# A change to a kernel

A Trainium2 kernel in raw Bass. Each change is traced through the code before it is run; then its result is given, and at the end why.

## The inputs

From the reference program:

~~~python
D_MODEL = 1024
BATCH = 1
SEQ = 1024
DEPTH = 1
MEM_LEN = 256
EPS = 1e-6
SB_HEADS = 16
SB_HEAD_DIM = 64
SB_WIDTH = SB_HEADS * SB_HEAD_DIM
SB_BLOCK = 128
SSD_EXPAND = 2
SSD_INNER = SSD_EXPAND * D_MODEL
SSD_HEAD_DIM = 64
SSD_HEADS = SSD_INNER // SSD_HEAD_DIM
SSD_GROUPS = 4
SSD_HEADS_PER_GROUP = SSD_HEADS // SSD_GROUPS
SSD_STATE = 128
SSD_CONV = 4
SSD_CHUNK = 128
SSD_CONV_DIM = SSD_INNER + 2 * SSD_GROUPS * SSD_STATE
MEM_HEADS = 4
MEM_HEAD_DIM = 256
MEM_WIDTH = MEM_HEADS * MEM_HEAD_DIM
N_BRANCHES = 3
D_FF = 4 * D_MODEL
IN_SIZES = (3 * SB_WIDTH, SSD_INNER, SSD_CONV_DIM, SSD_HEADS, MEM_WIDTH, N_BRANCHES * D_MODEL)
D_IN_PROJ = int(sum(IN_SIZES))
SPLIT_POINTS = tuple(int(v) for v in np.cumsum(IN_SIZES)[:-1])
kernel_name = "hybrid_gated_stickbreak_ssd_memxattn_block"
_drawn_inputs = setup_inputs
def setup_inputs(seed: int = 0) -> dict:
    key = jax.random.key(seed)
    ks = jax.random.split(key, 24)
    nrm = jax.random.normal
    f32 = jnp.float32
    def gain(k, n):
        return 1.0 + 0.05 * nrm(k, (DEPTH, n), f32)
    dt0 = jnp.exp(jax.random.uniform(ks[6], (DEPTH, SSD_HEADS), f32, minval=np.log(1e-3), maxval=np.log(1e-1)))
    dt_bias = dt0 + jnp.log(-jnp.expm1(-dt0))
    return {
        "x": nrm(ks[0], (BATCH, SEQ, D_MODEL), f32),
        "mem": nrm(ks[1], (BATCH, MEM_LEN, D_MODEL), f32),
        "norm_mix_pre": gain(ks[2], D_MODEL),
        "w_in": nrm(ks[3], (DEPTH, D_MODEL, D_IN_PROJ), f32) * D_MODEL ** -0.5,
        "conv_w": nrm(ks[4], (DEPTH, SSD_CONV, SSD_CONV_DIM), f32) * SSD_CONV ** -0.5,
        "conv_b": 0.02 * nrm(ks[5], (DEPTH, SSD_CONV_DIM), f32),
        "dt_bias": dt_bias,
        "a_log": jnp.log(jax.random.uniform(ks[7], (DEPTH, SSD_HEADS), f32, minval=1.0, maxval=16.0)),
        "d_skip": 1.0 + 0.1 * nrm(ks[8], (DEPTH, SSD_HEADS), f32),
        "ssd_norm": gain(ks[9], SSD_INNER),
        "norm_mem": gain(ks[10], D_MODEL),
        "w_mem_kv": nrm(ks[11], (DEPTH, D_MODEL, 2 * MEM_WIDTH), f32) * D_MODEL ** -0.5,
        "w_sb_out": nrm(ks[12], (DEPTH, SB_WIDTH, D_MODEL), f32) * SB_WIDTH ** -0.5,
        "w_ssd_out": nrm(ks[13], (DEPTH, SSD_INNER, D_MODEL), f32) * SSD_INNER ** -0.5,
        "w_mem_out": nrm(ks[14], (DEPTH, MEM_WIDTH, D_MODEL), f32) * MEM_WIDTH ** -0.5,
        "w_o": nrm(ks[15], (DEPTH, D_MODEL, D_MODEL), f32) * D_MODEL ** -0.5,
        "norm_mix_post": gain(ks[16], D_MODEL),
        "norm_mlp_pre": gain(ks[17], D_MODEL),
        "w_up": nrm(ks[18], (DEPTH, D_MODEL, D_FF), f32) * D_MODEL ** -0.5,
        "w_down": nrm(ks[19], (DEPTH, D_FF, D_MODEL), f32) * D_FF ** -0.5,
        "norm_mlp_post": gain(ks[20], D_MODEL),
    }
def setup_inputs(seed=0):
    import zlib
    import numpy as np
    out = dict(_drawn_inputs(seed))
    spreads = {}
    factors = {'conv_b': 16.615, 'norm_mem': 8.0, 'd_skip': 7.632, 'ssd_norm': 8.0}
    for name, (base, spread) in spreads.items():
        noise = np.random.default_rng([zlib.crc32(name.encode()), seed]).standard_normal(out[name].shape)
        drawn = base * np.exp(spread * noise) if base else spread * noise
        out[name] = __import__('jax').numpy.asarray(drawn.astype(out[name].dtype))
    for name, factor in factors.items():
        out[name] = (out[name] * factor).astype(out[name].dtype)
    return out
~~~

## The kernel

This version passes the check below. Parts that the changes do not touch are left out, as marked.

~~~python
from contextlib import ExitStack, contextmanager
from dataclasses import dataclass
from typing import Any
import concourse.bass as bass
from concourse import mybir
F32 = mybir.dt.float32
F32R = mybir.dt.float32r
ALU = mybir.AluOpType
ACT = mybir.ActivationFunctionType
AX_X = mybir.AxisListType.X
P = 128
D = 1024
KB = D // P
S = 1024
TB = S // P
# ... lines 16 to 175 left out
def front(nc, ctx, a, proj, qk, kv, decay, table, dt_out, xh, xl, consts):
# ... lines 177 to 327 left out
    def tensor(pe):
        def turn(i):
            pe.wait_ge(normed, i + 1)
            if i >= 2:
                pe.wait_ge(gained, i - 1)
            for k in range(KB):
                last = nc.tensor.transpose(turned[i % 2][:, k * P:(k + 1) * P], u[:, i % 2, k * P:(k + 1) * P],
                                           consts["ident"][:])
            last.then_inc(turned_done, 1)
# ... lines 337 to 354 left out
        for i in range(3):
            turn(i)
        for i in range(TB // 2):
            for n in range(2):
# ... lines 359 to 365 left out
                if 2 * i + n + 3 < TILES:
                    turn(2 * i + n + 3)
# ... lines 368 to 464 left out
    def vector(dve):
# ... lines 466 to 473 left out
        def scale_turned(i):
            dve.wait_ge(turned_done, i + 1)
            if i >= 2:
                dve.wait_ge(u_split, i - 1)
                dve.wait_ge(u_hi, i - 1)
            which = 0 if i < TB else 1
            nc.vector.tensor_tensor(by_block(scaled[:, i % 2]), by_block(turned[i % 2]),
                                    gains[:, which][:, :, None].broadcast_to([P, KB, P]), ALU.mult).then_inc(gained, 1)
# ... lines 482 to 486 left out
        for i in range(TILES + 2):
            if i < TILES:
                invert(i)
            if 0 < i <= TILES:
                scale_turned(i - 1)
# ... lines 492 to 528 left out
def stick_breaking(nc, ctx, before, w_in, conv_w, conv_b, proj, qk, y, uh, ul, consts):
# ... lines 530 to 662 left out
    def tensor(pe):
        def turn(u):
            kind, n, j0, cnt = units[u]
            if kind == "v" and u == at_event[n * STEPS + V_AT][0]:
                pe.wait_ge(v_loaded, 16 * (n + 1))
            if u == 0:
                pe.wait_ge(before.hi_out[1], Z0 // 2)
            if u >= 2:
                pe.wait_ge(lo_done, u - 1)
            for j in range(j0, j0 + cnt):
                if kind == "v":
                    src = v_raw[:, j * P:(j + 1) * P]
                else:
                    c = j - (TB - 1 - n % TB)
                    src = beta[:, n % 3, c * P:(c + 1) * P]
                last = nc.tensor.transpose(ps_t[:, u % 2, (j - j0) * P:(j - j0 + 1) * P], src, consts["ident"][:])
            last.then_inc(turned, 1)
# ... lines 680 to 729 left out
        for i in range(EVENTS):
# ... lines 731 to 742 left out
            for u in at_event[i]:
                turn(u)
# ... lines 745 to 1357 left out
def merge_branches(nc, ctx, w_out, proj, kv, y, squares, ssd_gain, merged, consts):
# ... lines 1359 to 1392 left out
    multiplied, summed = sem("mult"), sem("summed")
# ... lines 1394 to 1529 left out
    def tensor(pe):
# ... lines 1531 to 1565 left out
        def turn(u, j):
            c = u * STEPS + j
            pe.wait_ge(prob_done, c + 1)
            if c:
                pe.wait_ge(pt_split, c)
            for m in range(MB):
                last = nc.tensor.transpose(ps_t[:, m * P:(m + 1) * P], prob[:, m * P:(m + 1) * P], consts["ident"][:])
            last.then_inc(turned, 1)
# ... lines 1574 to 1598 left out
        for slot in range(SLOTS):
            u, j = memory_step(slot)
            if u is not None:
                if u and j < 2:
                    weigh_values(u - 1, j)
                if u < UNITS:
                    if j:
                        turn(u, j - 1)
# ... lines 1607 to 1623 left out
    def scalar(act, early):
# ... lines 1625 to 1649 left out
        def round_v(h):
            act.wait_ge(v_turned, h + 1)
            if h:
                act.wait_ge(y_mm, 4 * h)
            nc.scalar.activation(vh[:], ps_y[:].rearrange("p (m d) -> p m d", m=MB), ACT.Copy).then_inc(v_hi, 1)
# ... lines 1655 to 1681 left out
        for slot in range(SLOTS):
# ... lines 1683 to 1692 left out
            if u is not None:
                if u and j < 2:
                    evacuate(u - 1, j)
                if u < UNITS:
# ... lines 1697 to 1700 left out
                    if j == 3 and u % 2 == 0:
                        round_v(u // 2)
# ... lines 1703 to 1713 left out
    def vector(dve, early):
        def normalize(kk):
            g = (kk - KB) // GB
            dve.wait_ge(y_loaded[kk % RAW], 16 * (kk // RAW + 1))
            dve.wait_ge(g_inverted, 2 * g + 2)
            nc.vector.scalar_tensor_tensor(raw[:, kk % RAW], raw[:, kk % RAW], gain[:, kk - KB:kk - KB + 1],
                                           rstd[:, g % 2], ALU.mult, ALU.mult).then_inc(y_normed, 1)
# ... lines 1721 to 1739 left out
        def rest_of_v(h):
            dve.wait_ge(v_hi, h + 1)
            nc.vector.tensor_tensor(vl[:], ps_y[:].rearrange("p (m d) -> p m d", m=MB), vh[:].bitcast(F32),
                                    ALU.subtract).then_inc(v_split, 1)
# ... lines 1744 to 1770 left out
        for slot in range(SLOTS + 1):
# ... lines 1772 to 1782 left out
            if u is not None and u < UNITS:
# ... lines 1784 to 1789 left out
                if j == 3 and u % 2 == 0:
                    rest_of_v(u // 2)
# ... lines 1792 to 1795 left out
            for kk in range(KB, 3 * KB):
                if slot == norm_slot(kk):
                    normalize(kk)
# ... lines 1799 to 1808 left out
def mix_and_mlp(nc, ctx, merge, merged, w_o, x, mix_gain, mlp_gain, w_up, w_down, closing_gain, h, f_kept, dst, consts):
# ... lines 1810 to 1815 left out
    BACK, SUMS = 5, 4
    S1, S2, S3, A22, S4 = range(BACK)
# ... lines 1818 to 1880 left out
    t1_made, t1_hi, t1_split, t2_made, t2_hi, t2_split = (
# ... lines 1882 to 1925 left out
    def sync(sp):
# ... lines 1927 to 1931 left out
        def raw_free(n):
# ... lines 1933 to 1936 left out
            elif (n - RAW) % 2:
                sp.wait_ge(summed_up, 4 * ((n - RAW) // 2 + 1))
                sp.wait_ge(back_split[A22], (n - RAW) // 2 + 1)
# ... lines 1940 to 1956 left out
        def load_f(n):
            b, cols = n % N_UP, (FIRST_COLS, LAST_COLS)[n // N_UP]
            if n < SUMS:
                for which in (S1, S2, S3, S4):
# ... lines 1961 to 1978 left out
            if 1 <= t <= RAW:
                load_item(t - 1)
        load_item(3)
        for c in range(PAIRS):
            for n in (2 * c + 4, 2 * c + 5):
                load_item(n)
            if c == PAIRS - 1:
                for n in range(2):
                    load_f(n)
            store_lower(c)
            store_upper(c)
        for n in range(2, SUMS):
            load_f(n)
        sp.wait_ge(p_done[3], PAIRS)
        sp.wait_ge(h_stored, 16 * TB)
        for n in range(N_DOWN):
            if n + RAW < N_DOWN:
                if N_UP + n + RAW >= N_UP + 4:
                    load_item(N_UP + n + RAW)
            if n + SUMS < N_DOWN:
                load_f(n + SUMS)
            if n == 8:
                sp.dma_start(closing, closing_gain).then_inc(gains_loaded, 16)
            if 8 <= n < 8 + TB:
                sp.dma_start(h_tiles[:, n - 8], h[columns(n - 8), :]).then_inc(h_back, 16)
            for t in range(TB // 2):
                if n == N_UP + 12 + 5 * t:
                    sp.wait_ge(finished, t + 1)
                    sp.dma_start(dst[columns(t), :], out_tiles[:, t]).then_inc(stored, 16)
        for t in range(TB // 2, TB):
            if t == TB - 1:
                sp.wait_ge(last_added, 1)
            else:
                sp.wait_ge(finished, t + 1)
            sp.dma_start(dst[columns(t), :], out_tiles[:, t]).then_inc(stored, 16)
        sp.wait_ge(stored, 16 * TB)
    def gpsimd(pool):
        def minus(out, x, y):
            return nc.gpsimd.tensor_tensor(out, x, y, ALU.subtract)
        def first_sums(t):
            j = t - TB // 2
            pool.wait_ge(gained, t + 1)
            pool.wait_ge(v_split, TB // 2)
            pool.wait_ge(m_split, M_AT[t, 0] + 1)
            v = by_block(turned_scaled)
            t1 = T1_raw[:, :, columns(j)]
            minus(t1, v[:, 0:Q], B11[0][:, :, columns(j)].bitcast(F32)).then_inc(t1_half, 1)
            pool.wait_ge(t1_half, j + 1)
            minus(t1, t1, B11[1][:, :, columns(j)].bitcast(F32)).then_inc(t1_made, 1)
            pool.wait_ge(t1_made, j + 1)
            if j >= 2:
                pool.wait_ge(t2_split, j - 1)
                pool.wait_ge(t3_half, j - 1)
                pool.wait_ge(t4_half, j - 1)
            minus(by_token(t2_raw[j % 2]), v[:, Q:KB], t1).then_inc(t2_made, 1)
        def third_sums(t):
            j = t - TB // 2
            pool.wait_ge(mixed, TB)
            pool.wait_ge(t2_made, j + 1)
            t3 = T3_raw[:, :, columns(j)]
# ... lines 2039 to 2045 stand in the diff
            if c == 0:
                pool.wait_ge(m_scaled, TB)
            else:
                pool.wait_ge(back_split[S1], c)
            nc.gpsimd.tensor_tensor(sums[0], quarter_of(lower, 0), quarter_of(lower, 1), ALU.add).then_inc(summed_up, 1)
            pool.wait_ge(summed_up, 4 * c + 1)
# ... lines 2052 to 2057 stand in the diff
                pool.wait_ge(back_split[S3], c)
            minus(sums[2], quarter_of(upper, 0), quarter_of(lower, 0)).then_inc(summed_up, 1)
            pool.wait_ge(summed_up, 4 * c + 3)
            if c:
                pool.wait_ge(back_split[S4], c)
            minus(sums[3], quarter_of(upper, 1), sums[1]).then_inc(summed_up, 1)
        first_sums(4)
# ... lines 2065 to 2077 stand in the diff
            nc.gpsimd.tensor_tensor(out_tiles[:, t], out_tiles[:, t], h_tiles[:, t], ALU.add).then_inc(finished, 1)
    def tensor(pe):
        def products(t, k):
            for n in range(2):
                cols = slice(n * HALF, (n + 1) * HALF)
                for j, (l, r) in enumerate(split3((mh, wh), (ml, wl))):
                    last = nc.tensor.matmul(mix[t % T_SLOTS][:, cols], l[:, t % T_SLOTS, k], r[k][:, cols],
                                            start=(k == 0 and j == 0), stop=(k == KB - 1 and j == 2))
            return last
        def turn(t):
            pe.wait_ge(normed, t + 1)
            if t:
                pe.wait_ge(gained, t)
            for k in range(KB):
                last = nc.tensor.transpose(turned[:, k * P:(k + 1) * P], u[:, t % 2, k * P:(k + 1) * P],
                                           consts["ident"][:])
            last.then_inc(turned_done, 1)
        for k in range(KB):
            pe.wait_ge(o_split, k + 1)
            for t in range(2):
                if k in (FIRST.start, SECOND.start, THIRD.start):
                    pe.wait_ge(m_split, M_AT[t, k] + 1)
                last = products(t, k)
                if k == KB - 1:
                    last.then_inc(mixed, 1)
        for t in range(2, TB):
            pe.wait_ge(m_split, M_AT[t, 0] + 1)
            if t >= T_SLOTS:
                pe.wait_ge(m_scaled, t - T_SLOTS + 1)
            for k in range(KB):
                if k == KB // 2 and t >= 3:
                    turn(t - 2)
                last = products(t, k)
            last.then_inc(mixed, 1)
            if t == 2:
                turn(0)
        def product(p, c, factor, moving):
            for k in range(Q):
                for j, (l, r) in enumerate(split3(*zip(factor, moving))):
                    done = nc.tensor.matmul(bank(p, c), l[:, k * P:(k + 1) * P], r[:, k],
                                            start=(k == 0 and j == 0), stop=(k == Q - 1 and j == 2))
            done.then_inc(p_done[p], 1)
        def front(c, k_half):
            flat, cols = "p k n -> p (k n)", slice(k_half * HALF, (k_half + 1) * HALF)
            return tuple(x[:, up_slot(c)].rearrange(flat)[:, cols] for x in (mh, ml))
        def factor(which):
            return back_hi[which], back_lo[which]
        def p1(c):
            pe.wait_ge(front_split, c + 1)
            if c >= 2:
                pe.wait_ge(c12_made, c - 1)
            product(1, c, front(c, 0), B11)
        def p5(c):
            pe.wait_ge(back_split[S1], c + 1)
            if c:
                pe.wait_ge(p1_copied, c)
            product(5, c, factor(S1), T1)
        def p2(c):
            if c >= 2:
                pe.wait_ge(c22_made, c)
                pe.wait_ge(u4_made, c)
            product(2, c, front(c, 1), B21)
        def p6(c):
            pe.wait_ge(back_split[S2], c + 1)
            if c:
                pe.wait_ge(c11_made, c)
            product(6, c, factor(S2), T2)
        def p7(c):
            pe.wait_ge(back_split[S3], c + 1)
            if c == 1:
                pe.wait_ge(c11_made, 2)
            if c:
                pe.wait_ge(u2_made, c)
            product(7, c, factor(S3), T3)
        def p4(c):
            pe.wait_ge(back_split[A22], c + 1)
            if c == 1:
                pe.wait_ge(c22_made, 1)
                pe.wait_ge(u4_made, 1)
            if c:
                pe.wait_ge(u3_made, c)
            product(4, c, factor(A22), T4)
        def p3(c):
            pe.wait_ge(back_split[S4], c + 1)
            if c == 0:
                pe.wait_ge(p1_copied, 1)
            if c:
                pe.wait_ge(c21_made, c)
            product(3, c, factor(S4), B22)
        pe.wait_ge(v_split, TB // 2)
        pe.wait_ge(m_scaled, TB - 2)
        p1(0)
        p1(1)
# ... lines 2171 to 2178 stand in the diff
            if c >= 2:
                p1(c)
            if c == 0:
                pe.wait_ge(t1_split, TB // 2)
            p5(c)
            if c >= 2:
                p2(c)
            if c == 0:
                pe.wait_ge(t2_split, TB // 2)
            p6(c)
            if c == 0:
                pe.wait_ge(t3_split, TB // 2)
            p7(c)
            if c == 0:
                pe.wait_ge(t4_split, TB // 2)
            p4(c)
            if c == 0:
                pe.wait_ge(v_split, TB)
            p3(c)
        def down(n, t, first, last):
            local = t % (TB // 2)
            pe.wait_ge(dn_split, n + 1)
            pe.wait_ge(f_split, n + 1)
            slot = up_slot(PAIRS + n)
            dn = tuple(x[:, slot].rearrange("p k n -> p (k n)") for x in (mh, ml))
            for hf in range(2):
                cols = slice(hf * HALF, (hf + 1) * HALF)
                for j, (l, r) in enumerate(split3((back_hi[n % BACK], dn[0]), (back_lo[n % BACK], dn[1]))):
                    done = nc.tensor.matmul(acc[:, DOWN_PS[local], cols], l[:, columns(local)], r[:, cols],
                                            start=(first and j == 0), stop=(last and j == 2))
            return done
        pe.wait_ge(c12_made, PAIRS - 1)
        pe.wait_ge(p1_copied, PAIRS)
        for n in range(N_DOWN - GROUPED):
            for local in range(TB // 2):
                t = (n // N_UP) * TB // 2 + local
                if n == 0 and local == 1:
                    pe.wait_ge(c11_made, PAIRS)
                    pe.wait_ge(c22_made, PAIRS)
                    pe.wait_ge(u4_made, PAIRS)
                if n == 0 and local == 2:
                    pe.wait_ge(u2_made, PAIRS)
                    pe.wait_ge(u3_made, PAIRS)
                if n == 0 and local == 3:
                    pe.wait_ge(c21_made, PAIRS)
                    pe.wait_ge(c12_made, PAIRS)
                if n == N_UP:
                    pe.wait_ge(emptied[local % 2], local // 2 + 1)
                done = down(n, t, n % N_UP == 0, n % N_UP == N_UP - 1)
                if n == N_UP - 1:
                    done.then_inc(part_done, 1)
            if n != N_UP - 1:
                done.then_inc(block_used, 1)
        for t in range(TB // 2, TB):
            for n in range(N_DOWN - GROUPED, N_DOWN):
                done = down(n, t, False, n == N_DOWN - 1)
            done.then_inc(part_done, 1)
    def round_m(act, n):
        t, ks = M_PIECES[n]
        act.wait_ge(merge.summed, N_Y - 2 * KB + ks.stop)
# ... lines 2239 to 2258 left out
    def scalar(act):
# ... lines 2260 to 2273 left out
        def round_v(t):
            act.wait_ge(gained, t + 1)
            ks = slice(0 if t < TB // 2 else Q, KB)
            nc.scalar.activation(vh[:, ks, columns(t)], by_block(turned_scaled)[:, ks], ACT.Copy).then_inc(v_hi, 1)
        def round_t1(t):
            j = t - TB // 2
            act.wait_ge(t1_made, j + 1)
            nc.scalar.activation(T1[0][:, :, columns(j)], T1_raw[:, :, columns(j)], ACT.Copy).then_inc(t1_hi, 1)
        def round_t2(t):
            j = t - TB // 2
            act.wait_ge(t2_made, j + 1)
            act.wait_ge(mixed, TB)
            nc.scalar.activation(T2[0][:, :, columns(j)], by_token(t2_raw[j % 2]), ACT.Copy).then_inc(t2_hi, 1)
        def round_t3(t):
            j = t - TB // 2
            act.wait_ge(t3_made, j + 1)
            nc.scalar.activation(T3[0][:, :, columns(j)], T3_raw[:, :, columns(j)], ACT.Copy).then_inc(t3_hi, 1)
        def round_t4(t):
            j = t - TB // 2
            act.wait_ge(t4_made, j + 1)
            nc.scalar.activation(T4[0][:, :, columns(j)], T4_raw[:, :, columns(j)], ACT.Copy).then_inc(t4_hi, 1)
# ... lines 2295 to 2303 left out
        def source(which, c):
            return quarter_of(2 * c + 1, 1) if which == A22 else sums[{S1: 0, S2: 1, S3: 2, S4: 3}[which]]
        def round_back(which, c):
            if which == A22:
                act.wait_ge(w_loaded[raw_slot(2 * c + 1)], 16 * raw_loads(2 * c + 1))
            else:
                act.wait_ge(summed_up, 4 * c + {S1: 1, S2: 2, S3: 3, S4: 4}[which])
            if c:
                act.wait_ge(p_done[{S1: 5, S2: 6, S3: 7, A22: 4, S4: 3}[which]], c)
            elif which == A22:
                act.wait_ge(t2_made, TB // 2)
                act.wait_ge(v_split, TB)
            elif which == S4:
                act.wait_ge(turned_done, TB)
            else:
                act.wait_ge(h_stored, 16 * TB)
                act.wait_ge(normed, {S1: 6, S2: 7, S3: 8}[which])
            nc.scalar.activation(back_hi[which], source(which, c), ACT.Copy).then_inc(back_hi_done[which], 1)
        def copy_p1(c):
            act.wait_ge(p_done[1], c + 1)
            if c >= 2:
                act.wait_ge(u2_made, c - 1)
                act.wait_ge(c11_made, c - 1)
            nc.scalar.activation(p1_kept[c % 2], bank(1, c), ACT.Copy).then_inc(p1_copied, 1)
        def round_block(n):
            item = N_UP + n
            act.wait_ge(w_loaded[raw_slot(item)], 16 * raw_loads(item))
            if n < T_SLOTS:
                act.wait_ge(p_done[2], PAIRS - T_SLOTS + n + 1)
            else:
                act.wait_ge(block_used, n - T_SLOTS + 1 - (n - T_SLOTS >= N_UP - 1))
                if n - T_SLOTS == N_UP - 1:
                    act.wait_ge(part_done, TB // 2)
            nc.scalar.activation(mh[:, up_slot(PAIRS + n)].rearrange("p k n -> p (k n)"), raw[:, raw_slot(item)],
                                 ACT.Copy).then_inc(dn_hi, 1)
        def round_f(n):
            act.wait_ge(f_loaded[n % SUMS], 16 * (n // SUMS + 1))
            if n < BACK:
                act.wait_ge(p_done[(5, 6, 7, 4, 3)[n]], PAIRS)
            else:
                act.wait_ge(block_used, n - BACK + 1 - (n - BACK >= N_UP - 1))
                if n - BACK == N_UP - 1:
                    act.wait_ge(part_done, TB // 2)
            nc.scalar.activation(back_hi[n % BACK], f_raw(n), ACT.Copy).then_inc(f_hi, 1)
        def empty(local):
            act.wait_ge(part_done, local + 1)
            nc.scalar.activation(out_tiles[:, local], acc[:, DOWN_PS[local]], ACT.Copy).then_inc(emptied[0], 1)
        def root_of_out(t):
            if t < TB // 2:
                act.wait_ge(emptied[t % 2], t // 2 + 1)
                result = out_tiles[:, t]
            else:
                act.wait_ge(part_done, t + 1)
                result = acc[:, DOWN_PS[t - TB // 2]]
            if t:
                act.wait_ge(summed, t)
            else:
                for x in range(4):
                    act.wait_ge(f_stored[x], 16 * N_UP // 4)
            nc.scalar.activation(closing_square, result, ACT.Square, accum_out=stats[:, 0, t:t + 1]).then_inc(summed, 1)
            act.wait_ge(summed, t + 1)
            nc.scalar.activation(stats[:, 1, t:t + 1], stats[:, 0, t:t + 1], ACT.Sqrt, scale=1.0 / D,
                                 bias=consts["eps"][:]).then_inc(rooted, 1)
        for k in range(4, 6):
            round_w(act, k)
        for n in range(4, 6):
            round_m(act, n)
        for k in range(6, KB):
            round_w(act, k)
        round_m(act, M_AT[2, 0])
        root_of_mix(0)
        round_m(act, M_AT[3, 0])
        root_of_h(0)
        root_of_mix(1)
        root_of_h(1)
        round_v(0)
        for t in range(3, TB):
            root_of_mix(t - 1)
            if t + 1 < TB:
                round_m(act, M_AT[t + 1, 0])
            root_of_h(t - 1)
            round_v(t - 2)
            if t - 2 >= TB // 2:
                round_t1(t - 2)
# ... lines 2388 to 2415 stand in the diff
            if c >= 2:
                copy_p1(c)
            if c + 2 < PAIRS:
                round_front(c + 2)
            if c + 2 >= PAIRS:
                round_block(c + 2 - PAIRS)
            for which in (S1, S2, S3, A22, S4):
                if more:
                    round_back(which, c + 1)
                elif which in (S1, S2):
                    round_f(which)
        round_block(2)
        for n in range(2, N_DOWN):
            round_f(n)
            if n + 1 < N_DOWN and n >= 2:
                round_block(n + 1)
            if n == N_UP:
                empty(0)
                empty(2)
            for t in range(TB // 2):
                if n == N_UP + 6 + 5 * t:
                    root_of_out(t)
        for t in range(TB // 2, TB):
            root_of_out(t)
    def rest_of_m(dve, n):
        t, ks = M_PIECES[n]
        dve.wait_ge(m_hi, n + 1)
        nc.vector.tensor_tensor(ml[:, t % T_SLOTS, ks], merged[:, ks, columns(t)], mh[:, t % T_SLOTS, ks].bitcast(F32),
                                ALU.subtract).then_inc(m_split, 1)
    def rest_of_w(dve, k):
        dve.wait_ge(o_hi, k + 1)
        nc.vector.tensor_tensor(wl[k], raw[:, k % RAW], wh[k].bitcast(F32), ALU.subtract).then_inc(o_split, 1)
    def early_rests(dve, slot):
        if slot == 56:
            for k in range(3):
                rest_of_w(dve, k)
        if slot == 58:
            for n in range(0, 2):
                rest_of_m(dve, n)
        if slot == 61:
            rest_of_w(dve, 3)
        if slot == 64:
            for n in range(2, 4):
                rest_of_m(dve, n)
    def vector(dve):
        def add_to_x(t):
            dve.wait_ge(m_rooted, t + 1)
            nc.vector.reciprocal(m_stats[:, 2, t:t + 1], m_stats[:, 1, t:t + 1]).then_inc(m_inverted, 1)
            dve.wait_ge(m_inverted, t + 1)
            if t:
                dve.wait_ge(h_added, t)
            nc.vector.scalar_tensor_tensor(scaled, mix[t % T_SLOTS], m_stats[:, 2, t:t + 1], gain,
                                           ALU.mult, ALU.mult).then_inc(m_scaled, 1)
            dve.wait_ge(m_scaled, t + 1)
            dve.wait_ge(tile_loaded[t % T_SLOTS], 16 * (t // T_SLOTS + 1))
            nc.vector.tensor_tensor(tile[:, t % T_SLOTS], tile[:, t % T_SLOTS], scaled, ALU.add).then_inc(h_added, 1)
        def normalize(t):
            dve.wait_ge(h_rooted, t + 1)
            nc.vector.reciprocal(m_stats[:, 5, t:t + 1], m_stats[:, 4, t:t + 1]).then_inc(h_inverted, 1)
            dve.wait_ge(h_inverted, t + 1)
            if t >= 2:
                dve.wait_ge(turned_done, t - 1)
            nc.vector.tensor_scalar(u[:, t % 2], tile[:, t % T_SLOTS], m_stats[:, 5, t:t + 1], None,
                                    ALU.mult).then_inc(normed, 1)
        def scale_turned(t):
            dve.wait_ge(turned_done, t + 1)
            if t:
                dve.wait_ge(v_split, t)
            nc.vector.tensor_tensor(by_block(turned_scaled), by_block(turned),
                                    gains[:, :, None].broadcast_to([P, KB, P]), ALU.mult).then_inc(gained, 1)
        def rest_of_v(t):
            dve.wait_ge(v_hi, t + 1)
            ks = slice(0 if t < TB // 2 else Q, KB)
            nc.vector.tensor_tensor(vl[:, ks, columns(t)], by_block(turned_scaled)[:, ks],
                                    vh[:, ks, columns(t)].bitcast(F32), ALU.subtract).then_inc(v_split, 1)
        def rest_in_place(pair, plain_sum, j):
            hi, lo = (x[:, :, columns(j)] for x in pair)
            return nc.vector.tensor_tensor(lo, plain_sum[:, :, columns(j)], hi.bitcast(F32), ALU.subtract)
        def rest_of_t1(t):
            j = t - TB // 2
            dve.wait_ge(t1_hi, j + 1)
            dve.wait_ge(t2_made, j + 1)
            rest_in_place(T1, T1_raw, j).then_inc(t1_split, 1)
        def rest_of_t2(t):
            j = t - TB // 2
            dve.wait_ge(t2_hi, j + 1)
            nc.vector.tensor_tensor(T2[1][:, :, columns(j)], by_token(t2_raw[j % 2]),
                                    T2[0][:, :, columns(j)].bitcast(F32), ALU.subtract).then_inc(t2_split, 1)
        def rest_of_t3(t):
            j = t - TB // 2
            dve.wait_ge(t3_hi, j + 1)
            rest_in_place(T3, T3_raw, j).then_inc(t3_split, 1)
        def fourth_sums(t):
            j = t - TB // 2
            dve.wait_ge(mixed, TB)
            dve.wait_ge(t2_made, j + 1)
            t4 = T4_raw[:, :, columns(j)]
            nc.vector.tensor_tensor(t4, by_token(t2_raw[j % 2]), B21[0][:, :, columns(j)].bitcast(F32),
                                    ALU.subtract).then_inc(t4_half, 1)
            dve.wait_ge(t4_half, j + 1)
            nc.vector.tensor_tensor(t4, t4, B21[1][:, :, columns(j)].bitcast(F32), ALU.subtract).then_inc(t4_made, 1)
        def rest_of_t4(t):
            j = t - TB // 2
            dve.wait_ge(t4_hi, j + 1)
            rest_in_place(T4, T4_raw, j).then_inc(t4_split, 1)
        def rest_of_front(c):
            dve.wait_ge(front_hi, c + 1)
            hi, lo = (x[:, up_slot(c)].rearrange("p k n -> p (k n)") for x in (mh, ml))
            nc.vector.tensor_tensor(lo, raw[:, raw_slot(2 * c)], hi.bitcast(F32), ALU.subtract).then_inc(front_split, 1)
        def rest_of_back(which, c):
            dve.wait_ge(back_hi_done[which], c + 1)
            x = quarter_of(2 * c + 1, 1) if which == A22 else sums[{S1: 0, S2: 1, S3: 2, S4: 3}[which]]
            if which == S2:
                dve.wait_ge(summed_up, 4 * c + 4)
            nc.vector.tensor_tensor(back_lo[which], x, back_hi[which].bitcast(F32),
                                    ALU.subtract).then_inc(back_split[which], 1)
        def f_half(b, cols):
            return f_tiles[b % 4][:, cols]
        def squared_relu(b, cols, x):
            return nc.vector.scalar_tensor_tensor(f_half(b, cols), x, 0.0, x, ALU.max, ALU.mult)
        def slot_free(b):
            if b >= 4:
                dve.wait_ge(f_stored[b % 4], 16 * (b // 4))
        def c11(c):
            dve.wait_ge(p_done[2], c + 1)
            dve.wait_ge(p1_copied, c + 1)
            slot_free(2 * c)
            x = f_half(2 * c, FIRST_COLS)
            nc.vector.tensor_tensor(x, bank(2, c), p1_kept[c % 2], ALU.add).then_inc(c11_made, 1)
            dve.wait_ge(c11_made, c + 1)
            squared_relu(2 * c, FIRST_COLS, x).then_inc(c11_out, 1)
# ... lines 2547 to 2561 left out
            x = f_half(2 * c + 1, LAST_COLS)
            nc.vector.tensor_tensor(x, bank(5, c), u3, ALU.add).then_inc(c22_made, 1)
            dve.wait_ge(c22_made, c + 1)
            squared_relu(2 * c + 1, LAST_COLS, x).then_inc(c22_out, 1)
        def make_u4(c):
            nc.vector.tensor_tensor(u2, bank(5, c), u2, ALU.add).then_inc(u4_made, 1)
        def c21(c):
            dve.wait_ge(p_done[4], c + 1)
            x = f_half(2 * c + 1, FIRST_COLS)
            nc.vector.tensor_tensor(x, u3, bank(4, c), ALU.subtract).then_inc(c21_made, 1)
            dve.wait_ge(c21_made, c + 1)
            squared_relu(2 * c + 1, FIRST_COLS, x).then_inc(c21_out, 1)
        def c12(c):
            dve.wait_ge(p_done[3], c + 1)
            dve.wait_ge(u4_made, c + 1)
            x = f_half(2 * c, LAST_COLS)
            nc.vector.tensor_tensor(x, bank(3, c), u2, ALU.add).then_inc(c12_made, 1)
            dve.wait_ge(c12_made, c + 1)
            squared_relu(2 * c, LAST_COLS, x).then_inc(c12_out, 1)
        def rest_of_block(n):
            dve.wait_ge(dn_hi, n + 1)
            hi, lo = (x[:, up_slot(PAIRS + n)].rearrange("p k n -> p (k n)") for x in (mh, ml))
            nc.vector.tensor_tensor(lo, raw[:, raw_slot(N_UP + n)], hi.bitcast(F32), ALU.subtract).then_inc(dn_split, 1)
        def rest_of_f(n):
            dve.wait_ge(f_hi, n + 1)
            nc.vector.tensor_tensor(back_lo[n % BACK], f_raw(n), back_hi[n % BACK].bitcast(F32),
                                    ALU.subtract).then_inc(f_split, 1)
        def empty(local):
            dve.wait_ge(part_done, local + 1)
            nc.vector.tensor_copy(out_tiles[:, local], acc[:, DOWN_PS[local]]).then_inc(emptied[1], 1)
        def scale(t):
            dve.wait_ge(rooted, t + 1)
            nc.vector.reciprocal(stats[:, 2, t:t + 1], stats[:, 1, t:t + 1]).then_inc(inverted, 1)
            dve.wait_ge(inverted, t + 1)
            dve.wait_ge(gains_loaded, 48)
            result = out_tiles[:, t] if t < TB // 2 else acc[:, DOWN_PS[t - TB // 2]]
            nc.vector.scalar_tensor_tensor(out_tiles[:, t], result, stats[:, 2, t:t + 1], closing,
                                           ALU.mult, ALU.mult).then_inc(scaled_done, 1)
        for k in range(4, 6):
            rest_of_w(dve, k)
        for n in range(4, 6):
            rest_of_m(dve, n)
        for k in range(6, KB):
            rest_of_w(dve, k)
        rest_of_m(dve, M_AT[2, 0])
        dve.wait_ge(gains_loaded, 32)
        add_to_x(0)
        rest_of_m(dve, M_AT[3, 0])
        normalize(0)
        add_to_x(1)
        normalize(1)
        scale_turned(0)
        rest_of_v(0)
        for t in range(3, TB):
            add_to_x(t - 1)
            if t + 1 < TB:
                rest_of_m(dve, M_AT[t + 1, 0])
            normalize(t - 1)
            scale_turned(t - 2)
            rest_of_v(t - 2)
# ... lines 2622 to 2656 stand in the diff
                rest_of_front(c + 2)
            if c + 2 >= PAIRS:
                rest_of_block(c + 2 - PAIRS)
            if more:
                rest_of_back(S1, c + 1)
            else:
                rest_of_f(0)
            if c >= 2:
                c11(c)
            make_u2(c)
            if more:
                rest_of_back(S2, c + 1)
            else:
                rest_of_f(1)
            make_u3(c)
            make_u4(c)
            c22(c)
            if more:
                rest_of_back(S3, c + 1)
            c21(c)
            if more:
                rest_of_back(A22, c + 1)
            c12(c)
            if more:
                rest_of_back(S4, c + 1)
        rest_of_block(2)
        for n in range(2, N_DOWN):
            rest_of_f(n)
            if n + 1 < N_DOWN and n >= 2:
                rest_of_block(n + 1)
            if n == N_UP:
                empty(1)
                empty(3)
            for t in range(TB // 2):
                if n == N_UP + 6 + 5 * t:
                    scale(t)
        for t in range(TB // 2, TB):
            scale(t)
        dve.wait_ge(scaled_done, TB)
        dve.wait_ge(h_back, 16 * TB)
        nc.vector.tensor_tensor(out_tiles[:, TB - 1], out_tiles[:, TB - 1], h_tiles[:, TB - 1],
                                ALU.add).then_inc(last_added, 1)
    return Programs(sync, gpsimd, tensor, scalar, vector), EarlyMix(early_loads, early_rounds, early_rests)
def set_constants(nc, consts):
    with stage(nc) as ctx:
        set_, shaped = (nc.alloc_semaphore("const_set")), (nc.alloc_semaphore("const_shaped"))
        block = ctx.enter_context(nc.Block())
        @block.gpsimd
        def _(pool):
            for name, value in (("ident", 0.0), ("tri", 1.0), ("hidden", 0.0), ("ones", 1.0), ("one", 1.0), ("eps", EPS)):
                nc.gpsimd.memset(consts[name][:], value).then_inc(set_, 1)
            pool.wait_ge(set_, 6)
            ident, tri, hidden = consts["ident"][:], consts["tri"][:], consts["hidden"][:]
            nc.gpsimd.affine_select(out=ident, in_=ident, pattern=[[-1, P]], compare_op=ALU.not_equal, fill=1.0,
                                    base=0, channel_multiplier=1).then_inc(shaped, 1)
            nc.gpsimd.affine_select(out=tri, in_=tri, pattern=[[1, P]], compare_op=ALU.is_ge, fill=0.0,
                                    base=0, channel_multiplier=-1).then_inc(shaped, 1)
            nc.gpsimd.affine_select(out=hidden, in_=hidden, pattern=[[1, P]], compare_op=ALU.is_gt, fill=HIDDEN,
                                    base=1 - P, channel_multiplier=1).then_inc(shaped, 1)
def layer(nc, a, out, scratch):
    proj, qk, y, kv, h = (scratch[n] for n in ("proj", "qk", "y", "kv", "h"))
# ... lines 2718 to 2824 left out
~~~

## The check

Each version is built for the chip and then run in the instruction-level simulator with its race detector on. The run must end, and the outputs must be finite and agree with the reference within bounds. A version can fail by a data race, a semaphore race, a deadlock, NaN or inf, wrong values, a read of memory that it has not written, or a refusal by the build. The simulator fills memory that was never written with NaN and refuses most reads of bytes that still belong to an earlier tile.

## Change 1, to the kernel above

~~~diff
--- before.py
+++ after.py
@@ -2039,7 +2039,7 @@
             minus(t3, by_token(t2_raw[j % 2]), B11[0][:, :, columns(j)].bitcast(F32)).then_inc(t3_half, 1)
             pool.wait_ge(t3_half, j + 1)
             minus(t3, t3, B11[1][:, :, columns(j)].bitcast(F32)).then_inc(t3_made, 1)
-        def weight_sums(c):
+        def first_weight_sums(c):
             upper, lower = 2 * c, 2 * c + 1
             for n in (upper, lower):
                 pool.wait_ge(w_loaded[raw_slot(n)], 16 * raw_loads(n))
@@ -2052,6 +2052,8 @@
             if c:
                 pool.wait_ge(back_split[S2], c)
             minus(sums[1], sums[0], quarter_of(upper, 0)).then_inc(summed_up, 1)
+        def last_weight_sums(c):
+            upper, lower = 2 * c, 2 * c + 1
             if c == 0:
                 pool.wait_ge(turned_done, TB - 1)
             else:
@@ -2065,13 +2067,15 @@
         first_sums(5)
         third_sums(4)
         third_sums(5)
-        weight_sums(0)
+        first_weight_sums(0)
         first_sums(6)
         first_sums(7)
+        last_weight_sums(0)
         third_sums(6)
         third_sums(7)
         for c in range(1, PAIRS):
-            weight_sums(c)
+            first_weight_sums(c)
+            last_weight_sums(c)
         for t in range(TB - 1):
             pool.wait_ge(scaled_done, t + 1)
             pool.wait_ge(h_back, 16 * TB)
@@ -2171,8 +2175,8 @@
         turn(TB - 2)
         pe.wait_ge(m_scaled, TB - 1)
         p2(0)
+        turn(TB - 1)
         p2(1)
-        turn(TB - 1)
         pe.wait_ge(m_scaled, TB)
         pe.wait_ge(gained, TB)
         for c in range(PAIRS):
@@ -2388,28 +2392,29 @@
         round_front(0)
         root_of_mix(TB - 1)
         round_front(1)
+        round_t2(4)
+        copy_p1(0)
         root_of_h(TB - 1)
-        copy_p1(0)
+        round_t3(4)
+        copy_p1(1)
         round_v(TB - 2)
-        copy_p1(1)
-        for t in (4, 5):
-            round_t2(t)
+        round_t2(5)
+        round_t4(4)
+        round_t1(6)
+        round_v(TB - 1)
+        round_t3(5)
+        round_t4(5)
+        round_t1(7)
         round_back(S1, 0)
-        round_t1(TB - 2)
-        for t in (4, 5):
-            round_t3(t)
-            round_t4(t)
-        round_v(TB - 1)
-        round_t1(TB - 1)
+        round_t2(6)
+        round_t2(7)
         round_back(S2, 0)
-        for t in (6, 7):
-            round_t2(t)
+        round_t4(6)
         round_back(S3, 0)
-        for t in (6, 7):
-            round_t3(t)
+        round_t3(6)
+        round_t3(7)
         round_back(A22, 0)
-        for t in (6, 7):
-            round_t4(t)
+        round_t4(7)
         round_back(S4, 0)
         for c in range(PAIRS):
             more = c + 1 < PAIRS
@@ -2622,35 +2627,38 @@
             if t - 2 >= TB // 2:
                 rest_of_t1(t - 2)
         rest_of_front(0)
+        rest_of_front(1)
         add_to_x(TB - 1)
-        rest_of_front(1)
+        rest_of_t2(4)
         scale_turned(TB - 2)
+        normalize(TB - 1)
         rest_of_v(TB - 2)
-        normalize(TB - 1)
-        for t in (4, 5):
-            rest_of_t2(t)
-            fourth_sums(t)
+        rest_of_t3(4)
+        fourth_sums(4)
+        rest_of_t2(5)
+        scale_turned(TB - 1)
+        rest_of_t4(4)
+        rest_of_t1(6)
+        fourth_sums(5)
+        rest_of_v(TB - 1)
+        rest_of_t3(5)
+        rest_of_t4(5)
+        rest_of_t1(7)
         rest_of_back(S1, 0)
-        rest_of_t1(TB - 2)
-        scale_turned(TB - 1)
-        for t in (4, 5):
-            rest_of_t3(t)
-            rest_of_t4(t)
-        rest_of_v(TB - 1)
-        rest_of_t1(TB - 1)
+        rest_of_t2(6)
+        fourth_sums(6)
+        rest_of_t2(7)
+        rest_of_back(S2, 0)
+        fourth_sums(7)
+        rest_of_t4(6)
+        rest_of_back(S3, 0)
+        rest_of_t3(6)
+        rest_of_t3(7)
+        rest_of_back(A22, 0)
+        rest_of_t4(7)
+        rest_of_back(S4, 0)
         for c in range(2):
             c11(c)
-        rest_of_back(S2, 0)
-        for t in (6, 7):
-            rest_of_t2(t)
-            fourth_sums(t)
-        rest_of_back(S3, 0)
-        for t in (6, 7):
-            rest_of_t3(t)
-        rest_of_back(A22, 0)
-        for t in (6, 7):
-            rest_of_t4(t)
-        rest_of_back(S4, 0)
         for c in range(PAIRS):
             more = c + 1 < PAIRS
             if c + 2 < PAIRS:
~~~

### Trace

1. The diff, hunk by hunk.
 - Pool: `weight_sums` is split into `first_weight_sums` (`sums[0]`, `sums[1]`) and `last_weight_sums` (`sums[2]`, `sums[3]`). For c=0 the last part moves behind `first_sums(6)` and `first_sums(7)`. Semaphore `summed_up`.
 - PE: `turn(TB - 1)` moves from after `p2(1)` to before it. PSUM `turned`, bank(2,1); semaphores `turned_done`, `normed`, `gained`.
 - ACT: the `round_t1..t4`, `round_v`, `copy_p1`, `root_of_h` and `round_back` calls are reordered.
 - DVE: `rest_of_front(1)` moves before `add_to_x(7)`, `scale_turned(7)` goes before `rest_of_t1(6)`, and the `fourth_sums` and `rest_of_*` calls are interleaved. The `c11` calls go behind `rest_of_back(S4, 0)`. Buffers `turned_scaled`, `t2_raw`, T1 to T4, `back_lo`.

2. Pool split. `last_weight_sums` defines `upper, lower` again, so both names exist. Increments of `summed_up` for c=0 stay in the order 1, 2, 3, 4, and `sums[3]` reads `sums[1]` behind `wait_ge(summed_up, 4 * c + 3)`. For c≥1 the two parts run back to back as before. The counts hold. Where `sums[2]` lives is not printed; its wait `turned_done, TB - 1` is kept.

3. Counter order. Do the counted semaphores still mean the same tile? DVE makes `t2_split` for 4, 5, 6, 7, likewise `t3_split` and `t4_split`, and `t4_half` comes from `fourth_sums(4..7)` in order. ACT's `t2_hi`, `t3_hi`, `t4_hi`, `t1_hi` and `v_hi` also rise in tile order. Each value j+1 still names tile j.

4. `t2_raw` slots. `first_sums(6)` (j=2) rewrites slot 0 after `t2_split>=1`, `t3_half>=1` and `t4_half>=1`. `first_sums(7)` rewrites slot 1 after the same three at 2. ACT's read is covered, since `rest_of_t2` waits `t2_hi`. This buffer is protected in the new order.

5. PE move. `turn(7)` waits `normed>=8` and `gained>=7`. `normalize(7)` needs `h_rooted>=8` from `root_of_h(7)`, and before that on ACT stand only `round_t2(4)` and `copy_p1(0)`, which needs `p1(0)`, issued earlier on PE. `gained` 7 comes from `scale_turned(6)`, fed by `turn(6)`, also earlier. No cycle. The read of `turned` by `scale_turned(6)` is covered by `gained>=7`.

6. `rest_of_front(1)` before `add_to_x(7)`. Earlier, `front_split` 2 implied `m_scaled` 8, so `p1(1)` ran after the last read of mix. Now PE relies on `m_scaled, TB - 2` before `p1(0)`, `m_scaled, TB - 1` before `p2(0)`, and `m_scaled, TB` before the loop. These staged waits suit p1 banks apart from the mix slot of t=7, but the bank map is left out, so nothing is concluded from it.

7. `turned_scaled` is a single buffer: `by_block(turned_scaled)` has no slot index. Its writer is `scale_turned(t)`. Its readers are `round_v(t)` on ACT, `rest_of_v(t)` on DVE, and for t>=4 `first_sums(t)` on Pool, which reads `v[:, 0:Q]` and then `v[:, Q:KB]` in the instruction that increments `t2_made`. What orders Pool's read of tile t before the write of tile t+1? `scale_turned(t)` itself waits only `turned_done, t+1` and `v_split, t`. `v_split` comes from DVE's `rest_of_v` behind ACT's `v_hi`, neither of which involves Pool.

8. How the old order covered this: `rest_of_t1(t)` contains `dve.wait_ge(t2_made, j + 1)`. In the unrolled t loop `rest_of_t1(4)` ran before `scale_turned(5)` and `rest_of_t1(5)` before `scale_turned(6)`. After the loop came `rest_of_t1(TB - 2)`, with `t2_made>=3`, and then `scale_turned(TB - 1)`. The new order places `scale_turned(TB - 1)` first, with `rest_of_t4(4)` and `rest_of_t1(6)` behind it.

9. Does any other wait before `scale_turned(7)` imply `t2_made>=3`? On DVE: `rest_of_t2(4)` needs `t2_hi` 1. `scale_turned(6)` needs `turned_done` 7 and `v_split` 6. `normalize(7)` needs `h_rooted` 8. `rest_of_v(6)` needs `v_hi` 7. `rest_of_t3(4)` needs `t3_hi` 1. `fourth_sums(4)` needs `t2_made` 1. `rest_of_t2(5)` needs `t2_hi` 2. On ACT, the calls up to `round_t2(5)` reach `t2_made` 2 at most; `round_t1(6)` comes later. On PE, `turn(7)` needs `normed` 8 and `gained` 7. The highest implied value is `t2_made` 2, from `first_sums(5)`. Nothing orders `first_sums(6)` against the overwrite.

10. Could Pool be early enough anyway? Before `first_sums(6)` it runs `third_sums(4)`, `third_sums(5)` and `first_weight_sums(0)`, then waits `gained>=7`, `t2_split>=1`, and `t4_half>=1` for its last subtraction. That subtraction waits on DVE's `fourth_sums(4)`, which stands only two calls before `scale_turned(7)`. `gained>=7` is also met by 8, so nothing stops Pool from reading tile 7's values. A read-after-overwrite or an overlap is open on every schedule, and a detector based on ordering sees it regardless of timing. The Trainium skill's architecture page states that engines run in parallel and unsynchronized access to the same memory is a real hazard.

11. Deadlock, since that could come first. `first_sums(7)` needs `gained` 8, `t2_split` 2, `t3_half` 2 and `t4_half` 2. `fourth_sums(5)` follows `rest_of_t1(6)`, which needs `t1_hi` 3 and `t2_made` 3. Those need `first_sums(6)` and ACT's `round_t1(6)`, behind `round_t4(4)` with `t4_made` 1, already made. `rest_of_back(S2, 0)` needs `summed_up` 4, which follows `first_sums(7)`, whose needs from DVE all precede it there. `rest_of_t3(6)` needs `third_sums(6)`, which waits on nothing later. `c11(0)` moved later, yet `p5(0)` to `p3(0)` wait on none of its increments. No cycle among the printed lines.

12. Remaining overlay waits: `round_back(A22, 0)` keeps `t2_made>=4` and `v_split>=8`; S4 keeps `turned_done>=8`. These carry their own guards.

13. Weighing: the only established fault is the lost `t2_made>=3` ordering on `turned_scaled`, between DVE's `scale_turned(7)` write and Pool's `first_sums(6)` reads. It is unordered on every schedule. Wrong T1 and T2 columns could follow in the values, but the race should be reported first. The forecast is a data race.

Verdict before the run: it fails with a data race (chance of passing: 4 in 100).

### Result

The version failed with a data race.

~~~text
RaceCondition: Single-core race (core 0)
WRITE(ff_f_total) without proper synchronization with prior op READ(ff_f_total) which is Pool instruction #658, but this WRITE is only synchronized with Pool instructions through #651.
Prior Instruction I-18408 :  PL TensorTensor wait:S[ff_t4half]>=1 out=[dt.float32@ff_f_total_set+7168:[[8192, 128], [1, 512]]] in=[dt.float32@ff_f_total_set+6656:[[8192, 128], [1, 512]], dt.float32@ff_f_vl_set+768:[[8192, 128], [1024, 4], [1, 128]]] op=AluOpType.subtract  update:S[ff_t2made]++1
Current Instruction I-27469 : DVE TensorTensor wait:S[ff_vsplit]>=7 out=[dt.float32@ff_f_total_set+6144:[[8192, 128], [1, 1024]]] in=[dt.float32@ff_ps_set+1024:[[4096, 128], [1, 1024]], dt.float32@ff_gains_set:[[8, 128], [1, 8], [0, 128]]] op=AluOpType.mult  update:S[ff_gained]++1
~~~

## Trying a fix

Steps 7 to 9 found it: DVE I-27469 (`ff_vsplit`>=7) is `scale_turned(7)`, Pool #658 is `first_sums(6)`'s last read. Synchronization through #651 stops short. The repair must supply `t2_made>=3` before the write; a guard inside `scale_turned` covers every tile and keeps the order.

~~~diff
--- before.py
+++ after.py
@@ -2487,4 +2487,6 @@
             if t:
                 dve.wait_ge(v_split, t)
+            if t > TB // 2:
+                dve.wait_ge(t2_made, t - TB // 2)
             nc.vector.tensor_tensor(by_block(turned_scaled), by_block(turned),
                                     gains[:, :, None].broadcast_to([P, KB, P]), ALU.mult).then_inc(gained, 1)
~~~

Tiles 5, 6 and 7 now wait for `t2_made` 1, 2 and 3, so the last Pool read precedes each overwrite. No cycle appears: `first_sums(6)` needs `gained` 7, `t2_split` 1, `t3_half` 1 and `t4_half` 1, all supplied without `scale_turned(7)`. Tiles 5 and 6 already had these counts through `rest_of_t1`. The remaining risk is an overlay in left-out lines, such as `p1_kept` or the banks of `p1(1)`. A pass is likely. Chance of passing: 84 in 100.

The patched version passed the check.

The run confirms that the build, the race detector and the values accept the patched version, which was not run on a chip. The patch cures the fault and keeps every reordering of the change. It gives up only the freedom of `scale_turned(7)` to overwrite the tile while Pool still reads it. The overlays and banks that the forecast feared rest on left-out lines, and the check objected to none. No other printed place needs mending.

## Why change 1 failed

A single-slot buffer may be rewritten only after every reader on every engine has finished with the earlier tile. Before the change, Pool's reading of tile 6 was covered by a wait inside `rest_of_t1(TB - 2)`, which stood ahead of `scale_turned(TB - 1)`. The Trainium skill's architecture page says that engines run in parallel and that unsynchronized access to the same memory is a real hazard. A chip could therefore compute tile 6's columns of T1 or T2 from tile 7's values (not run).

The trace in hindsight. The forecast was right, for the right cause. Steps 7 to 9 decided it. Step 5 is false in "stand only `round_t2(4)` and `copy_p1(0)`": `round_front(0)`, `root_of_mix(TB - 1)` and `round_front(1)` also precede `root_of_h(TB - 1)` on ACT. Its conclusion of no cycle is supported by the patched version. Step 6 stayed open because the bank map is left out, and step 2 left the place of `sums[2]` unseen. The patched version keeps both orders, so the check objects to neither. The same pass bears out step 11's finding of no deadlock.

To carry over. When calls on one engine are reordered around the writer of a single-slot buffer, list each reader on other engines and check which wait before the write still covers it, including waits that sat inside a call now moved behind the writer.
